# A change to a kernel

A Trainium2 kernel in Tile. Each change is traced through the code before it is run; then its result is given, and at the end why.

## The inputs

From the reference program:

~~~python
D_MODEL = 2048
BATCH = 1
SEQ = 512
DEPTH = 1
CHUNK = 64
LEFT_CHUNKS = 8
BAND = LEFT_CHUNKS + 1
D_MIX = D_MODEL
D_ATTN = D_MIX // 2
D_CONV = D_MIX - D_ATTN
HEAD_DIM = 64
N_HEADS = D_ATTN // HEAD_DIM
REL_CLIP = 256
N_REL = 2 * REL_CLIP + 1
CONV_WIDTH = 3
D_IN_PROJ = 3 * D_ATTN + 3 * D_CONV
N_GROUPS = 4
EXPERTS_PER_GROUP = 8
N_EXPERTS = N_GROUPS * EXPERTS_PER_GROUP
TOP_K_INNER = 2
D_EXPERT = 512
MOE_BLOCK = 128
EPS = 1e-6
NEG_INF = -1e30
kernel_name = "hymba_chunk_attn_shortconv_hiermoe"
_drawn_inputs = setup_inputs
def setup_inputs(seed: int = 0) -> dict:
    key = jax.random.key(seed)
    ks = jax.random.split(key, 18)
    f32 = jnp.float32
    nrm = lambda k, shape, sc: (jax.random.normal(k, shape, f32) * sc).astype(f32)
    return {
        "x": nrm(ks[0], (BATCH, SEQ, D_MODEL), 1.0),
        "norm1": 1.0 + nrm(ks[1], (DEPTH, D_MODEL), 0.02),
        "w_in": nrm(ks[2], (DEPTH, D_MODEL, D_IN_PROJ), D_MODEL ** -0.5),
        "rel_bias": nrm(ks[3], (DEPTH, N_HEADS, N_REL), 0.1),
        "conv_w": nrm(ks[4], (DEPTH, CONV_WIDTH, D_CONV), CONV_WIDTH ** -0.5),
        "g_out_attn": 1.0 + nrm(ks[5], (DEPTH, D_ATTN), 0.02),
        "g_out_conv": 1.0 + nrm(ks[6], (DEPTH, D_CONV), 0.02),
        "w_out": nrm(ks[7], (DEPTH, D_MIX, D_MODEL), D_MIX ** -0.5),
        "norm2": 1.0 + nrm(ks[8], (DEPTH, D_MODEL), 0.02),
        "w_router_group": nrm(ks[9], (DEPTH, D_MODEL, N_GROUPS), D_MODEL ** -0.5),
        "b_router_group": nrm(ks[10], (DEPTH, N_GROUPS), 0.01),
        "w_router_expert": nrm(ks[11], (DEPTH, D_MODEL, N_EXPERTS), D_MODEL ** -0.5),
        "b_router_expert": nrm(ks[12], (DEPTH, N_EXPERTS), 0.01),
        "w_gate": nrm(ks[13], (DEPTH, N_EXPERTS, D_MODEL, D_EXPERT), D_MODEL ** -0.5),
        "w_up": nrm(ks[14], (DEPTH, N_EXPERTS, D_MODEL, D_EXPERT), D_MODEL ** -0.5),
        "w_down": nrm(ks[15], (DEPTH, N_EXPERTS, D_EXPERT, D_MODEL), D_EXPERT ** -0.5),
        "norm_final": 1.0 + nrm(ks[16], (D_MODEL,), 0.02),
    }
def setup_inputs(seed=0):
    import zlib
    import numpy as np
    out = dict(_drawn_inputs(seed))
    spreads = {}
    factors = {'g_out_attn': 2.93,
     'g_out_conv': 3.88,
     'norm2': 2.875,
     'b_router_group': 6.654,
     'b_router_expert': 7.548,
     'norm_final': 2.907}
    for name, (base, spread) in spreads.items():
        noise = np.random.default_rng([zlib.crc32(name.encode()), seed]).standard_normal(out[name].shape)
        drawn = base * np.exp(spread * noise) if base else spread * noise
        out[name] = __import__('jax').numpy.asarray(drawn.astype(out[name].dtype))
    for name, factor in factors.items():
        out[name] = (out[name] * factor).astype(out[name].dtype)
    return out
~~~

## The kernel

This version passes the check below. Parts that the changes do not touch are left out, as marked.

~~~python
from contextlib import ExitStack
import numpy as np
import concourse.bass as bass
import concourse.tile as tile
from concourse import mybir
from concourse._compat import with_exitstack
from concourse.masks import make_identity
F32 = mybir.dt.float32
F32R = mybir.dt.float32r
BF = mybir.dt.bfloat16
I32 = mybir.dt.int32
AF = mybir.ActivationFunctionType
ALU = mybir.AluOpType
AX = mybir.AxisListType
PSUM = bass.MemoryType.PSUM
P = 128
S = 512
D = 2048
KT = D // P
NT = S // P
H = 16
DH = 64
NE = 32
NG = 4
EG = 8
SLOT = 64
NOV = 16
# ... lines 28 to 42 left out
def tile_hymba_moe_layer(ctx, tc, xr, xT, smalls, wr, nf, b3, wv, wt, wo, wgu, wd, out, dbg=None):
    nc = tc.nc
    dbg = dbg or {}
    def pool(stack, name, bufs=1, space=None, side="left"):
        kw = dict(name=name, bufs=bufs, reuse_waits="tile", side=side)
        if space is not None:
            kw["space"] = space
        return stack.enter_context(tc.tile_pool(**kw))
    cs = pool(ctx, "cs")
    sm = cs.tile([P, NSM], F32, name="sm")
    def smc(k):
        a, b = _OFF[k]
        return sm[:, a:b]
    ident = cs.tile([P, P], F32, name="ident")
    tri = cs.tile([P, P], BF, name="tri")
    onesb = cs.tile([P, P], BF, name="onesb")
# ... lines 59 to 62 left out
    sac = cs.tile([P, 2 * NT], F32, name="sac")
    ssq2 = cs.tile([P, NT, 4], F32, name="ssq2")
    rs2 = cs.tile([P, NT], F32, name="rs2")
    def rsqrt(dst, src, scale, w):
        nc.vector.tensor_scalar(dst, src, scale, EPS, ALU.mult, ALU.add)
        nc.gpsimd.tensor_tensor(dst, dst, mhalf[:, 0:w], ALU.pow)
# ... lines 69 to 75 left out
    dense = ExitStack()
# ... lines 77 to 129 left out
    def rstd1():
# ... lines 131 to 136 left out
        rp = psT.tile([P, S], F32, name="pst", tag="pst")
# ... lines 138 to 140 left out
    PASS = ((0, 0), (0, 1), (1, 0))
    fill = []
    def run_fill(n):
        for _ in range(min(n, len(fill))):
# ... lines 145 to 147 left out
    def proj_v(b):
        ps = [pp.tile([P, S], F32, name="pp", tag="pp") for _ in range(NT)]
        for c in range(4):
# ... lines 151 to 153 left out
            for hf in range(2):
                w = split_w(raw[:, 2 * hf:2 * hf + 2, :], [P, 2, S])
                for j in range(2):
                    kt = 4 * c + 2 * hf + j
# ... lines 158 to 165 left out
    def proj_t(hb, nfill=None):
        ps = [pp.tile([P, S], F32, name="pp", tag="pp") for _ in range(2)]
        raws = [load_w(wt[hb, c], [P, 8, 256]) for c in range(2)]
        ws = [split_w(raws[0][:, 0:4, :], [P, 4, 256])]
        for s4 in range(4):
# ... lines 171 to 174 left out
            for j in range(4):
                kt = 4 * s4 + j
# ... lines 177 to 225 left out
    def attention(g, L1, R1, R2):
        seq = []
        for c in range(2):
            ct = 2 * g + c
# ... lines 230 to 248 left out
    for g in range(4):
        L1, R1, R2 = [], [], []
        ps = proj_t(g, FR)
        for c in range(2):
            tmp = ap.tile([P, S], F32, name="tmp", tag="tmp", bufs=2)
# ... lines 254 to 261 left out
        ps = proj_t(4 + g, FR)
        drain_fill()
        for c in range(2):
            tmp = ap.tile([P, S], F32, name="tmp", tag="tmp", bufs=2)
            nc.vector.tensor_tensor(tmp, ps[c], rstdB, ALU.mult)
            for par in range(2):
                lo, hi = 64 * par, 64 * par + 64
                r1 = ap.tile([P, S], F32R, name="R1", tag="R1", bufs=4)
                r2 = ap.tile([P, S], F32R, name="R2", tag="R2", bufs=4)
                nc.scalar.copy(r1[0:64], tmp[lo:hi])
                nc.scalar.copy(r1[64:128], tmp[lo:hi])
                nc.vector.tensor_tensor(r2[0:64], tmp[lo:hi], r1[lo:hi].bitcast(F32), ALU.subtract)
                nc.vector.tensor_tensor(r2[64:128], tmp[lo:hi], r1[lo:hi].bitcast(F32), ALU.subtract)
                R1.append(r1)
                R2.append(r2)
        attention(g, L1, R1, R2)
    cw = smc("cw").rearrange("p (c w) -> p c w", c=8)
    for hb in range(4):
        us, ys = [], []
        ps = proj_t(8 + hb, FR)
        for c in range(2):
            u = ap.tile([P, S], F32, name="u", tag="u", bufs=2)
            nc.vector.tensor_tensor(u, ps[c], rstdB, ALU.mult)
            us.append(u)
        ps = proj_t(12 + hb, FR)
        for c in range(2):
            ct = 2 * hb + c
            z = ap.tile([P, S + 2], F32, name="z", tag="tmp", bufs=2)
# ... lines 290 to 292 left out
            nc.vector.tensor_tensor(cg, ps[c], rstdB, ALU.mult)
            nc.gpsimd.tensor_tensor(z[:, 2:S + 2], cg, us[c], ALU.mult)
            nc.scalar.activation(y, z[:, 2:S + 2], AF.Copy, scale=cw[:, ct, 2:3])
            nc.vector.scalar_tensor_tensor(y, z[:, 1:S + 1], cw[:, ct, 1:2], y, ALU.mult, ALU.add)
            nc.vector.scalar_tensor_tensor(y, z[:, 0:S], cw[:, ct, 0:1], y, ALU.mult, ALU.add)
            ys.append(y)
        ps = proj_t(16 + hb)
        for c in range(2):
            ct = 2 * hb + c
            bg = ap.tile([P, S], F32, name="bg", tag="pt", bufs=4)
            sq = ap.tile([P, S], F32, name="sqc", tag="pt", bufs=4)
            nc.vector.tensor_tensor(bg, ps[c], rstdB, ALU.mult)
            nc.gpsimd.tensor_tensor(CT[:, ct, :], bg, ys[c], ALU.mult)
            nc.scalar.activation(sq, CT[:, ct, :], AF.Square)
            nc.gpsimd.tensor_tensor(accC, accC, sq, ALU.add)
    attn.close()
    psA.close()
    phA.close()
    if "at" in dbg:
        nc.sync.dma_start(dbg["at"], AT)
        nc.sync.dma_start(dbg["ct"], CT)
    xp = pool(ctx, "xp")
    X = xp.tile([P, NT, D], F32, name="X")
    bt = pool(ctx, "bt")
    def load_b():
        for t in range(NT):
# ... lines 319 to 325 stand in the diff
    map_ = pool(mixAs, "map", side="right")
    mC, mA = [None] * 4, [None] * 4
    for pl, mm, nm in ((mcp, mC, "mC"), (map_, mA, "mA")):
        for c in (3, 2, 1, 0):
            mm[c] = (pl.tile([P, 2, S], F32R, name=f"{nm}h{c}"), pl.tile([P, 2, S], F32R, name=f"{nm}l{c}"))
    gout = smc("gout")
    psB = ExitStack()
    psR = pool(psB, "psR", bufs=1, space=PSUM, side="right")
    psL = pool(psB, "psL", bufs=1, space=PSUM, side="right")
    psPs = ExitStack()
    psP = pool(psPs, "psP", bufs=6, space=PSUM)
    def mix_split(src, mm, o, ct):
        g = gout[:, o + ct:o + ct + 1]
        hi, lo = (m[:, ct % 2, :] for m in mm[ct // 2])
        nc.scalar.activation(hi, src[:, ct, :], AF.Copy, scale=g)
        nc.vector.scalar_tensor_tensor(lo, src[:, ct, :], g, hi.bitcast(F32), ALU.mult, ALU.subtract)
    for ct in range(8):
        mix_split(AT, mA, 0, ct)
    def norms():
        sps = psR.tile([P, 2 * NT], F32, name="tr", tag="tr")
        for k, acc in enumerate((accA, accC)):
            for t in range(NT):
                nc.tensor.matmul(sps[:, 4 * k + t:4 * k + t + 1], acc[:, P * t:P * t + P], onesf,
                                 start=True, stop=True)
        nc.vector.tensor_copy(sac, sps)
        rsqrt(sac, sac, 1.0 / 1024, 8)
# ... lines 352 to 377 stand in the diff
    chunks = {}
    def load_e(src):
        n = nload[0]
        nload[0] += 1
        k = n if n < ONCE0 else n - ONCE0 + 100 if n < ONCE0 + 4 else (n - 4) % RING
        if k < 6:
            t = P3[:, 2048 * k:2048 * k + 2048]
        elif k >= 100:
            t = once[:, k - 100, :]
        else:
            t = er1.tile([P, 2048], F32, name="ew", tag="ew", bufs=RING - 6)
        nc.sync.dma_start(t, src)
        return t
    def prefetch(e, lo=0, hi=12):
        srcs = [wgu[e, c] for c in range(8)] + [wd[e, c] for c in range(4)]
        chunks.setdefault(e, []).extend(load_e(s) for s in srcs[lo:hi])
    def sumsq(db, t):
        junk = bt.tile([P, S], F32, name="junk", tag="junk", bufs=1)
        nc.scalar.activation(junk, X[:, t, S * db:S * db + S], AF.Square, accum_out=ssq2[:, t, db:db + 1])
    for db in range(3):
        out_half(db, 0, mA)
        out_half(db, 1, mC)
        for t in range(NT):
            sumsq(db, t)
        for q in range(4):
            kt = 4 * db + q
            tr = psR.tile([P, S], F32, name="tr", tag="tr")
            for t in range(NT):
                nc.tensor.transpose(tr[:, P * t:P * t + P], X[:, t, P * kt:P * kt + P], ident)
            xt = bt.tile([P, S], F32, name="x1T", tag="x1T", bufs=2)
            nc.scalar.copy(xt, tr)
            nc.tensor.matmul(lgp, wrr[:, kt, :], xt, start=kt == 0, stop=kt == 11)
        if db < 2:
            prefetch(0, 3 * db, 3 * db + 3)
    out_half(3, 0, mA)
    mixAs.close()
    accp = pool(ctx, "accp")
# ... lines 415 to 421 stand in the diff
    prefetch(0, 10, 12)
    prefetch(1, 0, 3)
# ... lines 424 to 519 stand in the diff
        def unit(kt):
            if kt % 4 == 0:
                box.append(psX.tile([P, 4, w], F32, name="xps", tag="gx", bufs=3))
            ps = box[-1]
            for t in range(NT):
                nc.tensor.matmul(ps[:, kt % 4, :], X[:, t, P * kt:P * kt + P], Sm[:, t, :],
                                 start=t == 0, stop=t == NT - 1)
            if kt % 4 == 3:
                nc.vector.tensor_tensor(xg[:, kt - 3:kt + 1, :], ps,
                                        g2b[:, kt - 3:kt + 1].unsqueeze(2).to_broadcast([P, 4, w]), ALU.mult)
        return xg, [lambda kt=kt: unit(kt) for kt in range(KT)]
    todo = []
    def run(n):
        for _ in range(min(n, len(todo))):
            todo.pop(0)()
    def gate_up(xg, offs, ch, nf_, pre=None):
        pss = [psX.tile([P, S], F32, name="gu", tag="gx", bufs=3) for _ in offs]
        for c in range(8):
            w = ch[c].rearrange("p (j g f) -> p j g f", j=2, g=2)
            if pre is not None:
                pre(c)
            for j in range(2):
                kt = 2 * c + j
                for o, ps in zip(offs, pss):
                    for g in range(2):
                        nc.tensor.matmul(ps[64 * g:64 * g + 64, :], xg[:, kt, o:o + SLOT], w[:, j, g, :],
                                         start=kt == 0, stop=kt == KT - 1)
            run(nf_ if isinstance(nf_, int) else nf_[c])
        return pss
    def act1(ps, rcol):
        sg = bt.tile([SLOT, S], F32, name="sg", tag="junk", bufs=1)
        a = bt.tile([SLOT, S], F32, name="a", tag="r1", bufs=1)
        nc.scalar.activation(sg, ps[0:64, :], AF.Silu, scale=rcol[0:64])
        nc.vector.scalar_tensor_tensor(a, ps[64:128, :], rcol[64:128], sg, ALU.mult, ALU.mult)
        return a
    def act2(a):
        tp = psM.tile([P, 4, SLOT], F32, name="mp", tag="cb", bufs=3)
        for f in range(4):
            nc.tensor.transpose(tp[:, f, :], a[:, P * f:P * f + P], ident[0:64, 0:64])
        aT = wk.tile([P, 4, SLOT], F32, name="aT", tag="aT", bufs=2)
        nc.scalar.copy(aT, tp)
        return aT
    def down(halves, ch, Yh, Yl, nf_, post=None):
        for db in range(4):
            w = ch[8 + db].rearrange("p (f c) -> p f c", f=4)
            for aT, wcol, r0 in halves:
                ps = psX.tile([P, 256], F32, name="dn", tag="dn", bufs=2)
# ... lines 567 to 570 left out
                for hh in range(2):
                    c0 = 512 * db + 256 * hh
                    src = ps[64 * hh:64 * hh + 64, :]
                    wc = wcol[64 * hh:64 * hh + 64]
                    nc.scalar.activation(Yh[r0:r0 + 64, c0:c0 + 256], src, AF.Copy, scale=wc)
                    nc.vector.scalar_tensor_tensor(Yl[r0:r0 + 64, c0:c0 + 256], src, wc,
                                                   Yh[r0:r0 + 64, c0:c0 + 256].bitcast(F32), ALU.mult, ALU.subtract)
            if post is not None:
                post(db)
            run(nf_)
    def gate_up_light(xg, o, ch, nf_, pre=None):
        ps = psX.tile([P, S], F32, name="gu", tag="gx", bufs=3)
        for c in range(8):
            w = ch[c].rearrange("p (j g f) -> p j g f", j=2, g=2)
            if pre is not None:
                pre(c)
            for j in range(2):
                for g in range(2):
                    r = 64 * j + 32 * g
                    nc.tensor.matmul(ps[r:r + 32, :], xg[:, 2 * c + j, o:o + 32], w[:, j, g, :],
                                     start=c == 0, stop=c == 7)
            run(nf_)
# ... lines 593 to 606 stand in the diff
            nc.tensor.transpose(tp[:, f, :], a[:, P * f:P * f + P], ident[0:32, 0:32])
        aT = wk.tile([P, 4, 32], F32, name="aTl", tag="aT", bufs=2)
        nc.scalar.copy(aT, tp)
        run(1)
        return aT
    def down_light(aT, ch, w32, Yh, Yl, r0, nf_, post=None):
        for dp in range(2):
            ps = psX.tile([P, 256], F32, name="dn", tag="dn", bufs=2)
            ws = [ch[8 + 2 * dp + b].rearrange("p (f c) -> p f c", f=4) for b in range(2)]
            for f in range(4):
                for k in range(4):
                    nc.tensor.matmul(ps[32 * k:32 * k + 32, :], aT[:, f, :],
                                     ws[k // 2][:, f, 256 * (k % 2):256 * (k % 2) + 256],
                                     start=f == 0, stop=f == 3)
            for k in range(4):
                c0 = 1024 * dp + 256 * k
                src, wc = ps[32 * k:32 * k + 32, :], w32[32 * k:32 * k + 32]
                nc.scalar.activation(Yh[r0:r0 + 32, c0:c0 + 256], src, AF.Copy, scale=wc)
                nc.vector.scalar_tensor_tensor(Yl[r0:r0 + 32, c0:c0 + 256], src, wc,
                                               Yh[r0:r0 + 32, c0:c0 + 256].bitcast(F32), ALU.mult, ALU.subtract)
            if post is not None:
# ... lines 628 to 630 left out
    def slot_t(Sm, w):
        tp = psM.tile([w, S], F32, name="mp", tag="cb", bufs=3)
        for t in range(NT):
            nc.tensor.transpose(tp[:, P * t:P * t + P], Sm[:, t, :], ident)
        ST = bt.tile([w, S], F32R, name="ST", tag="x1T", bufs=2)
        nc.vector.tensor_copy(ST, tp)
        return ST
    def comb(ST, Yh, Yl, w, t, db, base):
        sl = slice(S * db, S * db + S)
        cb = psM.tile([P, S], F32, name="cb", tag="cb", bufs=3)
        nc.tensor.matmul(cb, ST[:, P * t:P * t + P], Yh[0:w, sl], start=True, stop=False)
        nc.tensor.matmul(cb, ST[:, P * t:P * t + P], Yl[0:w, sl], start=False, stop=True)
        nc.vector.tensor_tensor(ACC[:, t, sl], base[:, t, sl], cb, ALU.add)
    def comb_units(Sm, Yh, Yl, w, base):
        box = []
        us = [lambda: box.append(slot_t(Sm, w))]
        for db in range(4):
# ... lines 648 to 660 stand in the diff
        r = rt([P, NT, 2, NE], f"rhs{k}")
        nc.vector.tensor_tensor(r[:, :, 0, :], OHk[k], wgt.unsqueeze(2).to_broadcast([P, NT, NE]), ALU.mult)
# ... lines 663 to 691 stand in the diff
    yp = pool(ctx, "yp")
    NV = NE + len(HEAVY)
    eidx, cap = smc("eidx"), smc("cap")
    key = rt([P, NE], "key", keep=True)
    rank = rt([P, NE], "rank", keep=True)
    perm = rt([P, NE], "perm", keep=True)
    npos = rt([P, NE], "npos", keep=True)
    xe = rt([P, NE], "xe", keep=True)
    xtot = rt([P, 1], "xtot", keep=True)
    ctl = rt([1, NE + 1], "ctl", I32, keep=True)
    ovi = rt([1, NOV], "ovi", I32, keep=True)
    RKv = rt([P, NT, NV], "RKv", keep=True)
    WRv = rt([P, 2, NV], "WRv", keep=True)
    W32 = rt([P, NE - LIGHT], "W32", keep=True)
    Wh = rt([P, NT, len(HEAVY), 2], "Wh", keep=True)
    ovt = None
    def sq3(ap2, a):
        return ap2.rearrange("p (a b) -> p a b", a=a)
    def pick(dst, m, row, sc, a):
        nc.vector.tensor_tensor(sc, m, row.unsqueeze(1).to_broadcast([P, a, NE]), ALU.mult)
        nc.vector.tensor_reduce(dst, sc, AX.X, ALU.add)
    def perm_matrix(m):
        nc.vector.tensor_tensor(m, rank.unsqueeze(1).to_broadcast([P, NE, NE]),
                                eidx.unsqueeze(2).to_broadcast([P, NE, NE]), ALU.is_equal)
    def order():
        ta = wk.tile([P, 2048], F32, name="ta", tag="xg", bufs=2)
        m, sc = sq3(ta[:, 0:1024], NE), sq3(ta[:, 1024:2048], NE)
        nc.vector.scalar_tensor_tensor(key, cnt, 32.0, smc("rev"), ALU.mult, ALU.add)
        nc.vector.tensor_tensor(sc, key.unsqueeze(1).to_broadcast([P, NE, NE]),
                                key.unsqueeze(2).to_broadcast([P, NE, NE]), ALU.is_gt)
        nc.vector.tensor_reduce(rank, sc, AX.X, ALU.add)
# ... lines 723 to 725 left out
        for t in range(NT):
            pick(RKv[:, t, 0:NE], m, RK[:, t, :], sc, NE)
        for k in range(2):
            pick(WRv[:, k, 0:NE], m, WR[:, k, :], sc, NE)
        for j, h in enumerate(HEAVY):
            nc.vector.tensor_scalar(RKv[:, :, NE + j:NE + j + 1], RKv[:, :, h:h + 1], -float(SLOT), None, ALU.add)
            sch = sq3(ta[:, 1024:1024 + NT * NE], NT)
            nc.vector.tensor_tensor(sch, wtok, m[:, h:h + 1, :].to_broadcast([P, NT, NE]), ALU.mult)
            nc.vector.tensor_reduce(Wh[:, :, j, 0:1], sch, AX.X, ALU.add)
            nc.vector.tensor_copy(Wh[:, :, j, 1:2], rs2.unsqueeze(2))
# ... lines 736 to 738 left out
        pick(npos, m, cnt, sc, NE)
        sc7 = ta[:, 1024:1024 + NE * 8].rearrange("p (a b) -> p a b", a=NE)
        nc.vector.tensor_tensor(npos, npos, cap, ALU.subtract)
        nc.vector.tensor_tensor(sc7, npos.unsqueeze(2).to_broadcast([P, NE, 8]),
                                smc("thr").unsqueeze(1).to_broadcast([P, NE, 8]), ALU.is_gt)
        nc.vector.tensor_reduce(xe, sc7, AX.X, ALU.add)
        nc.vector.tensor_reduce(xtot, xe, AX.X, ALU.add)
        nc.vector.tensor_copy(ctl[:, NE:NE + 1], xtot[0:1, :])
    def slot_values(dst, rkcol, vals):
        rm = bt.tile([P, NT, 2, SLOT], F32, name="rm", tag="r1", bufs=1)
        for d in range(2):
            nc.vector.tensor_tensor(rm[:, :, d, :], iota1.unsqueeze(1).to_broadcast([P, NT, SLOT]),
                                    rkcol.to_broadcast([P, NT, SLOT]), ALU.is_equal)
        lp = psM.tile([P, 2], F32, name="mp", tag="cb", bufs=3)
        for t in range(NT):
            nc.tensor.matmul(lp, rm[:, t, :, :], vals[:, t, :], start=t == 0, stop=t == NT - 1)
        nc.vector.tensor_copy(dst, lp)
    def ytile():
        Yh = yp.tile([P, D], F32R, name="Yh", tag="Yh", bufs=1)
        Yl = yp.tile([P, D], F32R, name="Yl", tag="Yl", bufs=1)
# ... lines 759 to 765 stand in the diff
        cmp = sq3(ta[:, 0:1024], NE)
        EO, df = sq3(ta[:, 1024:1536], NOV), sq3(ta[:, 1536:2048], NOV)
        ge, mo = sq3(tb[:, 0:512], NOV), sq3(tb[:, 512:1024], NOV)
        st, ob, eo, wp = tb[:, 1024:1056], tb[:, 1056:1072], tb[:, 1072:1088], tb[:, 1088:1120]
        sc = sq3(tb[:, 0:1024], NE)
        nc.vector.tensor_tensor(cmp, eidx.unsqueeze(1).to_broadcast([P, NE, NE]),
                                eidx.unsqueeze(2).to_broadcast([P, NE, NE]), ALU.is_lt)
        pick(st, cmp, xe, cmp, NE)
        oi = eidx[:, 0:NOV].unsqueeze(2).to_broadcast([P, NOV, NE])
        nc.vector.tensor_tensor(df, oi, st.unsqueeze(1).to_broadcast([P, NOV, NE]), ALU.subtract)
        nc.vector.tensor_tensor(EO, df, xe.unsqueeze(1).to_broadcast([P, NOV, NE]), ALU.is_lt)
        nc.vector.tensor_scalar(ge, df, 0.0, None, ALU.is_ge)
        nc.vector.tensor_tensor(EO, EO, ge, ALU.mult)
        nc.vector.scalar_tensor_tensor(df, df, float(SLOT), cap.unsqueeze(1).to_broadcast([P, NOV, NE]),
                                       ALU.mult, ALU.add)
        nc.vector.tensor_tensor(df, df, EO, ALU.mult)
        nc.vector.tensor_reduce(ob, df, AX.X, ALU.add)
        pick(eo, EO, perm, df, NOV)
        nc.vector.tensor_copy(ovi, eo[0:1, :])
        for t in range(NT):
            pick(RKo[:, t, :], EO, RKv[:, t, 0:NE], mo, NOV)
            nc.vector.tensor_tensor(RKo[:, t, :], RKo[:, t, :], ob, ALU.subtract)
        perm_matrix(cmp)
        for t in range(NT):
            pick(wp, cmp, wtok[:, t, :], sc, NE)
            pick(Wo[:, t, :], EO, wp, mo, NOV)
    def overflow_block():
        e = nc.sync.value_load(ovi[0:1, 0:1], min_val=0, max_val=NE - 1)
        RKo, Wo, tmp = (sq3(ovt[:, k, :], NT) for k in range(3))
        rhs_o = sq3(ovt[:, 3, 0:2 * NT], NT)
        So = select(RKo[:, :, 0:1], 1)
        xo, us = gather_units(So, SLOT)
# ... lines 798 to 800 left out
        nc.vector.tensor_copy(rhs_o[:, :, 1:2], rs2.unsqueeze(2))
        wro = wk.tile([P, 2], F32, name="wro", tag="wro", bufs=1)
        slot_values(wro, RKo[:, :, 0:1], rhs_o)
        ch = [load_e(wgu[bass.ds(e, 1), c].rearrange("o p f -> (o p) f")) for c in range(8)]
        ps, = gate_up(xo, (0,), ch, 0)
# ... lines 806 to 809 left out
        for u in comb_units(So, Yh, Yl, SLOT, ACC):
            u()
        for arr in (RKo, Wo):
            nc.vector.tensor_copy(tmp[:, :, 0:NOV - 1], arr[:, :, 1:NOV])
            nc.vector.tensor_copy(arr[:, :, 0:NOV - 1], tmp[:, :, 0:NOV - 1])
        tmpi = wk.tile([1, NOV], I32, name="shi", tag="shi", bufs=1)
        nc.vector.tensor_copy(tmpi[:, 0:NOV - 1], ovi[:, 1:NOV])
        nc.vector.tensor_copy(ovi[:, 0:NOV - 1], tmpi[:, 0:NOV - 1])
    def overflow():
        nblk = nc.values_load(ctl[0:1, NE:NE + 1], min_val=0, max_val=NOV - 1,
# ... lines 820 to 835 left out
    def pump(n):
        used[0] += n
        while nload[0] < 12 * len(loads):
# ... lines 839 to 849 left out
            src = wgu[e, c] if c < 8 else wd[e, c - 8]
# ... lines 851 to 860 left out
    def rcol(c):
# ... lines 862 to 864 left out
    def rows(p):
        n = len(units[p])
        Sm = select(vcols(units[p]), n, P // n)
# ... lines 868 to 870 left out
    def step(p):
        nonlocal cur, prev, nfb
        c0, c1 = units[p][:2]
        Sm, xg, gu_ = cur
        cur = None
# ... lines 876 to 879 left out
        if p and not last and not late(p + 1):
            cur = rows(p + 1)
            todo.extend(cur[2])
        Yh, Yl = ytile()
        pre = None
        if p and late(p):
            def pre(c):
                if c % 2 == 0:
                    for u in gu_[2 * c:2 * c + 4]:
                        u()
        if len(units[p]) == 4:
            for i, c in enumerate(units[p]):
                ps = gate_up_light(xg, 32 * i, chunks[c], 1, None if i else pre)
                pump(8)
                aT = act_light(ps, rcol(c))
                down_light(aT, chunks[c], W32[:, c - LIGHT:c - LIGHT + 1], Yh, Yl, 32 * i, 1)
                pump(4)
        elif heavy:
            ps0, ps1 = gate_up(xg, (0, SLOT), chunks[c0], 2)
            pump(8)
            run(1)
            aTs = [act2(act1(ps, rcol(c))) for ps, c in ((ps0, c0), (ps1, c1))]
            down([(aTs[0], wcol(c0), 0), (aTs[1], wcol(c1), SLOT)], chunks[c0], Yh, Yl, 0)
            pump(4)
        else:
            if p == 0:
                ps = ps_first
            else:
                ps, = gate_up(xg, (0,), chunks[c0], (2, 2, 2, 2, 2, 2, 1, 1), pre)
            pump(8)
            if p:
                run(5)
                aT = act2(act1(ps, rcol(c0)))
            else:
                aT = act2(act1(ps, WR[:, 1, 0:1]))
                order()
                cur = rows(1)
                todo.extend(cur[2])
            down([(aT, wcol(c0) if p else WR[:, 0, 0:1], 0)], chunks[c0], Yh, Yl, 1 if p else 0)
            pump(4)
            if last:
                run(len(todo))
                nfb = wk.tile([P, D], F32, name="nfb", tag="xg", bufs=2)
                nc.scalar.dma_start(nfb, nf.to_broadcast([P, D]))
                ST = slot_t(Sm, 2 * SLOT)
            ps, = gate_up(xg, (SLOT,), chunks[c1], (1, 1, 1, 1, 1, 1, 1, 0) if p else 2)
            pump(8)
            run(len(todo))
            aT = act2(act1(ps, rcol(c1)))
            def finish(db):
                for t in range(NT):
                    comb(ST, Yh, Yl, 2 * SLOT, t, db, ACC)
                    sumsq_f(t, db)
            down([(aT, wcol(c1), SLOT)], chunks[c1], Yh, Yl, 0, finish if last else None)
            pump(4)
# ... lines 935 to 949 stand in the diff
    for t in range(NT):
        nc.vector.scalar_tensor_tensor(ACC[:, t, :], ACC[:, t, :], rsf[:, t:t + 1], nfb, ALU.mult, ALU.mult)
        nc.sync.dma_start(out[:, t, :], ACC[:, t, :])
def _layout(inputs):
    f = np.float32
    g = {k: np.asarray(v) for k, v in inputs.items()}
    x = g["x"][0]
    A = {}
    A["xr"] = x.reshape(NT, P, D).transpose(1, 0, 2)
    A["xT"] = x.T.reshape(KT, P, S).transpose(1, 0, 2)
    def col(v):
        return v.reshape(-1, P).T
    rb = np.concatenate([g["b_router_group"][0], g["b_router_expert"][0]])
    cst = {
        "g1": col(g["norm1"][0]),
        "gout": np.concatenate([col(g["g_out_attn"][0]), col(g["g_out_conv"][0])], axis=1),
        "g2": col(g["norm2"][0]),
        "cw": g["conv_w"][0].reshape(3, 8, P).transpose(2, 1, 0).reshape(P, 24),
        "rb": np.broadcast_to(rb, (P, 36)),
        "iota1": np.broadcast_to(np.arange(1, 65, dtype=f), (P, 64)),
        "desc": np.broadcast_to(np.arange(8, 0, -1, dtype=f), (P, 8)),
# ... lines 971 to 976 left out
    A["smalls"] = np.concatenate([cst[k] for k, _ in _COLS], axis=1)
    wr = np.concatenate([g["w_router_group"][0], g["w_router_expert"][0], np.zeros((D, 28), f)], axis=1)
    A["wr"] = wr.reshape(KT, P, 64).transpose(1, 0, 2)
    A["nf"] = g["norm_final"].reshape(1, D)
# ... lines 981 to 992 left out
    A["wd"] = g["w_down"][0].reshape(NE, 4, P, 4, S).transpose(0, 3, 2, 1, 4).reshape(NE, 4, P, D)
    return {k: np.ascontiguousarray(v, dtype=v.dtype) for k, v in A.items()}
_INS = ["xr", "xT", "smalls", "wr", "nf", "b3", "wv", "wt", "wo", "wgu", "wd"]
def kernel(**inputs):
# ... lines 997 to 1002 left out
    for name in _INS:
        a = A[name]
        arrays[f"in_{name}_dram"] = a
        args.append(nc.dram_tensor(f"in_{name}_dram", a.shape, mybir.dt.from_np(a.dtype), kind="ExternalInput").ap())
    args.append(nc.dram_tensor("out_0_dram", (P, NT, D), F32, kind="ExternalOutput").ap())
# ... lines 1008 to 1012 left out
~~~

## The check

Each version is built for the chip and then run in the instruction-level simulator with its race detector on. The run must end, and the outputs must be finite and agree with the reference within bounds. A version can fail by a data race, a semaphore race, a deadlock, NaN or inf, wrong values, a read of memory that it has not written, or a refusal by the build. The simulator fills memory that was never written with NaN and refuses most reads of bytes that still belong to an earlier tile. Tile gives a tile its slot at its first write; tiles of one tag take their slots in the order in which the code first writes them, while other ready work may be reordered; a deadlock over slots is found when the kernel is built.

## Change 1, to the kernel above

~~~diff
--- before.py
+++ after.py
@@ -319,7 +319,7 @@
             nc.sync.dma_start(X[:, t, :], xr[:, t, :])
         nc.sync.dma_start(wrr, wr)
         nc.vector.tensor_tensor(wrr, wrr, smc("g2").unsqueeze(2).to_broadcast([P, KT, 64]), ALU.mult)
-    wrr = bt.tile([P, KT, 64], F32, name="wrr", tag="wrr", bufs=1)
+    wrr = pool(dense, "wrrp", side="right").tile([P, KT, 64], F32, name="wrr", tag="wrr", bufs=1)
     mixCs = ExitStack()
     mcp = pool(mixCs, "mcp", side="right")
     mixAs = ExitStack()
@@ -352,26 +352,37 @@
         for ct in range(8):
             mix_split(CT, mC, 8, ct)
     lgp = psL.tile([64, S], F32, name="lgp", tag="lg")
-    def out_half(db, k, m):
+    def out_half(db, k, m, tail=None):
         ps = [psP.tile([P, S], F32, name="po", tag="po") for _ in range(NT)]
         raws = [load_w(wo[db, 2 * k + c], [P, 4, S]) for c in range(2)]
         ws = [split_w(raws[0][:, 0:2, :], [P, 2, S])]
+        def prods(t, ct):
+            for n, (a, bb) in enumerate(PASS):
+                nc.tensor.matmul(ps[t], m[ct // 2][a][:, ct % 2, P * t:P * t + P], ws[ct // 2][bb][:, ct % 2, :],
+                                 start=ct == 0 and n == 0, stop=ct == 7 and n == 2)
+        def add(t):
+            xs = X[:, t, S * db:S * db + S]
+            nc.vector.scalar_tensor_tensor(xs, ps[t], sac[:, 4 * k + t:4 * k + t + 1], xs, ALU.mult, ALU.add)
         for s2 in range(4):
             if s2 < 3:
                 o = 2 * ((s2 + 1) % 2)
                 ws.append(split_w(raws[(s2 + 1) // 2][:, o:o + 2, :], [P, 2, S]))
-            for j in range(2):
-                ct = 2 * s2 + j
-                for t in range(NT):
-                    for n, (a, bb) in enumerate(PASS):
-                        nc.tensor.matmul(ps[t], m[ct // 2][a][:, ct % 2, P * t:P * t + P], ws[s2][bb][:, j, :],
-                                         start=ct == 0 and n == 0, stop=ct == 7 and n == 2)
+            if tail is None or s2 < 2:
+                for ct in (2 * s2, 2 * s2 + 1):
+                    for t in range(NT):
+                        prods(t, ct)
             if db == 0 and k == 0 and s2 == 0:
                 norms()
                 load_b()
         for t in range(NT):
-            xs = X[:, t, S * db:S * db + S]
-            nc.vector.scalar_tensor_tensor(xs, ps[t], sac[:, 4 * k + t:4 * k + t + 1], xs, ALU.mult, ALU.add)
+            if tail is not None:
+                prods(t, 4)
+                prods(t, 5)
+                tail(t, 0)
+                prods(t, 6)
+                prods(t, 7)
+                tail(t, 1)
+            add(t)
     er1 = None
     once = None
     nload = [0]
@@ -415,7 +426,60 @@
     ACC = accp.tile([P, NT, D], F32, name="ACC")
     once = ACC
     prefetch(0, 6, 10)
-    out_half(3, 1, mC)
+    rp = pool(ctx, "rp")
+    lgT = bt.tile([64, S], F32, name="lgT", tag="r1", bufs=1)
+    nc.scalar.copy(lgT, lgp)
+    lps = psR.tile([P, NT, 64], F32, name="lps", tag="tr")
+    lg = rp.tile([P, NT, 36], F32, name="lg")
+    gsel = rp.tile([P, NT, 4], F32, name="gsel")
+    oo = [rp.tile([P, NT, 8], F32, name=f"o{k}") for k in range(2)]
+    mm = [rp.tile([P, NT], F32, name=f"m{k}") for k in range(3)]
+    OH = rp.tile([P, NT, NE], BF, name="OH")
+    xts = {}
+    def x1_rows(t):
+        sumsq(3, t)
+        nc.vector.tensor_reduce(rs2[:, t:t + 1], ssq2[:, t, :], AX.X, ALU.add)
+        rsqrt(rs2[:, t:t + 1], rs2[:, t:t + 1], 1.0 / D, 1)
+        tr = psP.tile([P, 4, P], F32, name="tr3", tag="po")
+        for q in range(4):
+            nc.tensor.transpose(tr[:, q, :], X[:, t, P * (12 + q):P * (13 + q)], ident)
+        xts[t] = bt.tile([P, 4, P], F32, name="x1T", tag="x1T", bufs=2)
+        nc.vector.tensor_copy(xts[t][:, 0:2, :], tr[:, 0:2, :])
+        nc.scalar.copy(xts[t][:, 2:4, :], tr[:, 2:4, :])
+    def first_max(o, m, src, n):
+        v = rp.tile([P, 1], F32, name="v", tag="v", bufs=4)
+        nc.vector.tensor_reduce(m, src, AX.X, ALU.max)
+        nc.vector.scalar_tensor_tensor(o, src, m, smc("desc")[:, 8 - n:8], ALU.is_equal, ALU.mult)
+        nc.vector.tensor_reduce(v, o, AX.X, ALU.max)
+        nc.vector.tensor_scalar(o, o, v, None, ALU.is_equal)
+    def route(t):
+        nc.tensor.matmul(lps[:, t, :], lgT[:, P * t:P * t + P], ident[0:64, 0:64], start=True, stop=False)
+        for q in range(4):
+            nc.tensor.matmul(lps[:, t, :], xts[t][:, q, :], wrr[:, 12 + q, :], start=False, stop=q == 3)
+        l = lg[:, t, :]
+        nc.vector.scalar_tensor_tensor(l, lps[:, t, 0:36], rs2[:, t:t + 1], smc("rb"), ALU.mult, ALU.add)
+        gs, o1, o2 = gsel[:, t, :], oo[0][:, t, :], oo[1][:, t, :]
+        first_max(gs, mm[0][:, t:t + 1], l[:, 0:4], 4)
+        em = rp.tile([P, 4, 8], F32, name="em", tag="em", bufs=2)
+        es = rp.tile([P, 2, 8], F32, name="es", tag="es", bufs=2)
+        nc.vector.tensor_tensor(em, l[:, 4:36].rearrange("p (g e) -> p g e", g=4),
+                                gs.unsqueeze(2).to_broadcast([P, 4, 8]), ALU.mult)
+        nc.vector.tensor_reduce(es[:, 0, :], em.rearrange("p g e -> p e g"), AX.X, ALU.add)
+        first_max(o1, mm[1][:, t:t + 1], es[:, 0, :], 8)
+        nc.vector.scalar_tensor_tensor(es[:, 1, :], o1, -3e38, es[:, 0, :], ALU.mult, ALU.add)
+        first_max(o2, mm[2][:, t:t + 1], es[:, 1, :], 8)
+        ob = rp.tile([P, 8], F32, name="ob", tag="ob", bufs=2)
+        nc.vector.tensor_tensor(ob, o1, o2, ALU.add)
+        nc.vector.tensor_tensor(OH[:, t, :].rearrange("p (g e) -> p g e", g=4),
+                                gs.unsqueeze(2).to_broadcast([P, 4, 8]),
+                                ob.unsqueeze(1).to_broadcast([P, 4, 8]), ALU.mult)
+    def tail(t, h):
+        if t:
+            (route if h else x1_rows)(t - 1)
+    with tc.manual_schedule(engines={mybir.EngineType.PE}):
+        out_half(3, 1, mC, tail)
+        x1_rows(NT - 1)
+        route(NT - 1)
     mixCs.close()
     dense.close()
     er1 = pool(ctx, "er1", side="right")
@@ -424,96 +488,62 @@
     wk = pool(ctx, "wk")
     rstack = ExitStack()
     rtp = pool(rstack, "rtp")
-    lgT = rtp.tile([64, S], F32, name="lgT")
-    nc.scalar.copy(lgT, lgp)
-    lg3 = psP.tile([64, S], F32, name="lg3", tag="po")
-    for t in range(NT):
-        tr = psP.tile([P, 4, P], F32, name="tr3", tag="po")
-        for q in range(4):
-            nc.tensor.transpose(tr[:, q, :], X[:, t, P * (12 + q):P * (13 + q)], ident)
-        xt = bt.tile([P, 4, P], F32, name="x1T", tag="x1T", bufs=2)
-        sumsq(3, t)
-        if t < 2:
-            sq_last = nc.scalar.copy(xt, tr)
-        else:
-            nc.vector.tensor_copy(xt, tr)
-        for q in range(4):
-            nc.tensor.matmul(lg3[:, P * t:P * t + P], wrr[:, 12 + q, :], xt[:, q, :],
-                             start=q == 0, stop=q == 3)
-        nc.vector.tensor_tensor(lgT[:, P * t:P * t + P], lgT[:, P * t:P * t + P], lg3[:, P * t:P * t + P], ALU.add)
     psPs.close()
+    psX = pool(ctx, "psX", space=PSUM)
+    if "lg" in dbg:
+        nc.sync.dma_start(dbg["lg"], lg)
     def rt(shape, name, dt=F32, keep=False):
         return (wk if keep else rtp).tile(shape, dt, name=name)
-    lps = psR.tile([P, NT, 64], F32, name="tr", tag="tr")
-    for t in range(NT):
-        nc.tensor.transpose(lps[:, t, :], lgT[:, P * t:P * t + P], ident[0:64, 0:64])
-    nc.vector.tensor_reduce(rs2, ssq2, AX.X, ALU.add)
-    rsqrt(rs2, rs2, 1.0 / D, NT)
-    lg = rt([P, NT, 36], "lg")
-    for t in range(NT):
-        nc.vector.scalar_tensor_tensor(lg[:, t, :], lps[:, t, 0:36], rs2[:, t:t + 1], smc("rb"), ALU.mult, ALU.add)
-    if "lg" in dbg:
-        nc.sync.dma_start(dbg["lg"], lg)
-    def first_max(src, n, nm):
-        m = rt([P, NT], nm + "m")
-        o = rt([P, NT, n], nm + "o")
-        d = smc("desc")[:, 8 - n:8].unsqueeze(1).to_broadcast([P, NT, n])
-        v = rt([P, NT], nm + "v")
-        nc.vector.tensor_reduce(m, src, AX.X, ALU.max)
-        nc.vector.tensor_tensor(o, src, m.unsqueeze(2).to_broadcast([P, NT, n]), ALU.is_equal)
-        nc.vector.tensor_tensor(o, o, d, ALU.mult)
-        nc.vector.tensor_reduce(v, o, AX.X, ALU.max)
-        nc.vector.tensor_tensor(o, o, v.unsqueeze(2).to_broadcast([P, NT, n]), ALU.is_equal)
-        return o, m
-    gl = lg[:, :, 0:4]
-    gsel, gm = first_max(gl, 4, "g")
-    gd = rt([P, NT, 4], "gd")
-    gs = rt([P, NT], "gs")
-    nc.vector.tensor_tensor(gd, gl, gm.unsqueeze(2).to_broadcast([P, NT, 4]), ALU.subtract)
-    nc.scalar.activation(gd, gd, AF.Exp)
-    nc.vector.tensor_reduce(gs, gd, AX.X, ALU.add)
-    em = rt([P, NT, 4, 8], "em")
-    es = rt([P, NT, 8], "es")
-    nc.vector.tensor_tensor(em, lg[:, :, 4:36].rearrange("p t (g e) -> p t g e", g=4),
-                            gsel.unsqueeze(3).to_broadcast([P, NT, 4, 8]), ALU.mult)
-    nc.vector.tensor_reduce(es, em.rearrange("p t g e -> p t e g"), AX.X, ALU.add)
-    o1, m1 = first_max(es, 8, "a")
-    es2 = rt([P, NT, 8], "es2")
-    nc.vector.scalar_tensor_tensor(es2, o1, -3e38, es, ALU.mult, ALU.add)
-    o2, m2 = first_max(es2, 8, "b")
-    w1 = rt([P, NT], "w1")
-    w2 = rt([P, NT], "w2")
-    nc.vector.tensor_tensor(w2, m2, m1, ALU.subtract)
-    nc.scalar.activation(w2, w2, AF.Exp)
-    nc.vector.scalar_tensor_tensor(w1, w2, 1.0, gs, ALU.add, ALU.mult)
-    nc.vector.reciprocal(w1, w1)
-    nc.vector.tensor_tensor(w2, w2, w1, ALU.mult)
-    OHk = []
-    for k, o in enumerate((o1, o2)):
-        oh = rt([P, NT, 4, 8], f"oh{k}")
-        nc.vector.tensor_tensor(oh, gsel.unsqueeze(3).to_broadcast([P, NT, 4, 8]),
-                                o.unsqueeze(2).to_broadcast([P, NT, 4, 8]), ALU.mult)
-        OHk.append(oh.rearrange("p t g e -> p t (g e)"))
-    OH = rt([P, NT, NE], "OH", BF)
-    nc.vector.tensor_tensor(OH, OHk[0], OHk[1], ALU.add)
-    rkp = psL.tile([P, NT, NE], F32, name="rkp", tag="lg")
-    nc.tensor.matmul(rkp, tri, OH, start=True, stop=False)
-    for t in range(NT - 1):
-        nc.tensor.matmul(rkp[:, t + 1:NT, :], onesb, OH[:, t:t + 1, :].to_broadcast([P, NT - 1 - t, NE]),
-                         start=False, stop=t == NT - 2)
-    rk = rt([P, NT, NE], "rk")
-    RK = rt([P, NT, NE], "RK", keep=True)
-    nc.vector.tensor_copy(rk, rkp)
-    nc.vector.scalar_tensor_tensor(RK, rk, 1.0, OH, ALU.add, ALU.mult)
     iota1 = smc("iota1")
     g2b = smc("g2")
-    psX = pool(ctx, "psX", space=PSUM)
     def select(rkcols, n, w=SLOT):
         Sm = wk.tile([P, NT, n * w], F32, name="Sm", tag="Sm", bufs=2)
         nc.vector.tensor_tensor(Sm.rearrange("p t (e s) -> p t e s", e=n),
                                 iota1[:, 0:w].unsqueeze(1).unsqueeze(1).to_broadcast([P, NT, n, w]),
                                 rkcols.unsqueeze(3).to_broadcast([P, NT, n, w]), ALU.is_equal)
         return Sm
+    rkp = psL.tile([P, NT, NE], F32, name="rkp", tag="lg")
+    RK = rt([P, NT, NE], "RK", keep=True)
+    Sm = wk.tile([P, NT, 2 * SLOT], F32, name="Sm", tag="Sm", bufs=2)
+    xg = wk.tile([P, KT, 2 * SLOT], F32, name="xg", tag="xg", bufs=2)
+    def first_gather(pss, k0, t):
+        for i, ps in enumerate(pss):
+            for q in range(4):
+                kt = k0 + 4 * i + q
+                nc.tensor.matmul(ps[:, q, :], X[:, t, P * kt:P * kt + P], Sm[:, t, :], start=t == 0, stop=t == NT - 1)
+            if t == NT - 1:
+                kt = k0 + 4 * i
+                nc.vector.tensor_tensor(xg[:, kt:kt + 4, :], ps,
+                                        g2b[:, kt:kt + 4].unsqueeze(2).to_broadcast([P, 4, P]), ALU.mult)
+    with tc.manual_schedule(engines={mybir.EngineType.PE}):
+        xps = [psX.tile([P, 4, P], F32, name="xps", tag="gx", bufs=3) for _ in range(2)]
+        for t in range(NT):
+            for u in range(t):
+                nc.tensor.matmul(rkp[:, t, :], onesb, OH[:, u, :], start=u == 0, stop=False)
+            nc.tensor.matmul(rkp[:, t, :], tri, OH[:, t, :], start=t == 0, stop=True)
+            nc.vector.scalar_tensor_tensor(RK[:, t, :], rkp[:, t, :], 1.0, OH[:, t, :], ALU.add, ALU.mult)
+            nc.vector.tensor_tensor(Sm[:, t, :].rearrange("p (e s) -> p e s", e=2),
+                                    iota1.unsqueeze(1).to_broadcast([P, 2, SLOT]),
+                                    RK[:, t, 0:2].unsqueeze(2).to_broadcast([P, 2, SLOT]), ALU.is_equal)
+            first_gather(xps, 0, t)
+    gs = rt([P, NT], "gs")
+    gd = rt([P, NT, 4], "gd")
+    w1 = rt([P, NT], "w1")
+    w2 = rt([P, NT], "w2")
+    nc.vector.tensor_tensor(gd, lg[:, :, 0:4], mm[0].unsqueeze(2).to_broadcast([P, NT, 4]), ALU.subtract)
+    nc.scalar.activation(gd, gd, AF.Exp)
+    nc.vector.tensor_reduce(gs, gd, AX.X, ALU.add)
+    nc.vector.tensor_tensor(w2, mm[2], mm[1], ALU.subtract)
+    nc.scalar.activation(w2, w2, AF.Exp)
+    nc.vector.scalar_tensor_tensor(w1, w2, 1.0, gs, ALU.add, ALU.mult)
+    nc.vector.reciprocal(w1, w1)
+    nc.vector.tensor_tensor(w2, w2, w1, ALU.mult)
+    OHk = []
+    for k, o in enumerate(oo):
+        oh = rt([P, NT, 4, 8], f"oh{k}")
+        nc.vector.tensor_tensor(oh, gsel.unsqueeze(3).to_broadcast([P, NT, 4, 8]),
+                                o.unsqueeze(2).to_broadcast([P, NT, 4, 8]), ALU.mult)
+        OHk.append(oh.rearrange("p t g e -> p t (g e)"))
     def gather_units(Sm, w):
         xg = wk.tile([P, KT, w], F32, name="xg", tag="xg", bufs=2)
         box = []
@@ -593,14 +623,14 @@
         return ps
     def act_light(ps, rcol):
         g2 = bt.tile([SLOT, S], F32, name="g2t", tag="x1T", bufs=2)
-        gs_ = bt.tile([32, 2, S], F32, name="gsum", tag="wrr", bufs=1)
+        gs_ = bt.tile([32, S], F32, name="gsum", tag="x1T", bufs=2)
         sg = bt.tile([32, S], F32, name="sg", tag="junk", bufs=1)
         a = bt.tile([32, S], F32, name="a", tag="r1", bufs=1)
         nc.scalar.copy(g2, ps[64:128, :])
-        nc.vector.tensor_tensor(gs_[:, 0, :], ps[0:32, :], g2[0:32, :], ALU.add)
-        nc.vector.tensor_tensor(gs_[:, 1, :], ps[32:64, :], g2[32:64, :], ALU.add)
-        nc.scalar.activation(sg, gs_[:, 0, :], AF.Silu, scale=rcol[0:32])
-        nc.vector.scalar_tensor_tensor(a, gs_[:, 1, :], rcol[0:32], sg, ALU.mult, ALU.mult)
+        nc.vector.tensor_tensor(gs_, ps[0:32, :], g2[0:32, :], ALU.add)
+        nc.vector.tensor_tensor(a, ps[32:64, :], g2[32:64, :], ALU.add)
+        nc.scalar.activation(sg, gs_, AF.Silu, scale=rcol[0:32])
+        nc.vector.scalar_tensor_tensor(a, a, rcol[0:32], sg, ALU.mult, ALU.mult)
         tp = psM.tile([P, 4, 32], F32, name="mp", tag="cb", bufs=3)
         run(2)
         for f in range(4):
@@ -648,13 +678,6 @@
             for t in range(NT):
                 us.append(lambda t=t, db=db: comb(box[0], Yh, Yl, w, t, db, base))
         return us
-    Sm = select(RK[:, :, 0:2], 2)
-    xg, gu_ = gather_units(Sm, 2 * SLOT)
-    def first(c):
-        if c % 2 == 0:
-            for u in gu_[2 * c:2 * c + 4]:
-                u()
-    ps_first, = gate_up(xg, (0,), chunks[0], 0, first)
     wtok = rt([P, NT, NE], "wtok", keep=True)
     rhs = []
     for k, wgt in enumerate((w1, w2)):
@@ -663,29 +686,42 @@
         nc.vector.tensor_tensor(r[:, :, 1, :], OHk[k], rs2.unsqueeze(2).to_broadcast([P, NT, NE]), ALU.mult)
         rhs.append(r)
     nc.vector.tensor_tensor(wtok, rhs[0][:, :, 0, :], rhs[1][:, :, 0, :], ALU.add)
-    lps2 = psR.tile([P, 2, NE], F32, name="tr", tag="tr")
-    for k in range(2):
-        tmp = rt([P, NT, NE], f"rt{k}")
-        rr = rt([P, NT], f"rr{k}")
-        nc.vector.tensor_tensor(tmp, OHk[k], RK, ALU.mult)
-        nc.vector.tensor_reduce(rr, tmp, AX.X, ALU.add)
-        rm = rtp.tile([P, NT, 2, SLOT], F32, name="rm", tag="rm", bufs=1)
-        for d in range(2):
-            nc.vector.tensor_tensor(rm[:, :, d, :], iota1.unsqueeze(1).to_broadcast([P, NT, SLOT]),
-                                    rr.unsqueeze(2).to_broadcast([P, NT, SLOT]), ALU.is_equal)
-        for t in range(NT):
-            nc.tensor.matmul(lps2, rm[:, t, :, :], rhs[k][:, t, :, :],
-                             start=k == 0 and t == 0, stop=k == 1 and t == NT - 1)
     WR = rt([P, 2, NE], "WR", keep=True)
-    nc.vector.tensor_copy(WR, lps2)
+    cnt = rt([P, NE], "cnt", keep=True)
+    def counts():
+        cntp = psL.tile([P, NE], F32, name="cntp", tag="lg")
+        for t in range(NT):
+            nc.tensor.matmul(cntp, onesb, OH[:, t, :], start=t == 0, stop=t == NT - 1)
+        nc.vector.tensor_copy(cnt, cntp)
+    def slots():
+        lps2 = psR.tile([P, 2, NE], F32, name="tr", tag="tr")
+        for k in range(2):
+            tmp = rt([P, NT, NE], f"rt{k}")
+            rr = rt([P, NT], f"rr{k}")
+            nc.vector.tensor_tensor(tmp, OHk[k], RK, ALU.mult)
+            nc.vector.tensor_reduce(rr, tmp, AX.X, ALU.add)
+            rm = rtp.tile([P, NT, 2, SLOT], F32, name="rm", tag="rm", bufs=1)
+            for d in range(2):
+                nc.vector.tensor_tensor(rm[:, :, d, :], iota1.unsqueeze(1).to_broadcast([P, NT, SLOT]),
+                                        rr.unsqueeze(2).to_broadcast([P, NT, SLOT]), ALU.is_equal)
+            for t in range(NT):
+                nc.tensor.matmul(lps2, rm[:, t, :, :], rhs[k][:, t, :, :],
+                                 start=k == 0 and t == 0, stop=k == 1 and t == NT - 1)
+        nc.vector.tensor_copy(WR, lps2)
+    def first(c):
+        if c in (2, 4):
+            ps = psX.tile([P, 4, P], F32, name="xps", tag="gx", bufs=3)
+            for t in range(NT):
+                first_gather([ps], 4 * c // 2 + 4, t)
+        if c == 1:
+            counts()
+        if c == 5:
+            slots()
+    with tc.manual_schedule(engines={mybir.EngineType.PE}):
+        ps_first, = gate_up(xg, (0,), chunks[0], 0, first)
     if "wrd" in dbg:
         nc.sync.dma_start(dbg["wrd"], WR)
         nc.sync.dma_start(dbg["RK"], RK)
-    cntp = psL.tile([P, NE], F32, name="cntp", tag="lg")
-    for t in range(NT):
-        nc.tensor.matmul(cntp, onesb, OH[:, t, :], start=t == 0, stop=t == NT - 1)
-    cnt = rt([P, NE], "cnt", keep=True)
-    nc.vector.tensor_copy(cnt, cntp)
     rstack.close()
     psB.close()
     psM = pool(ctx, "psM", space=PSUM, side="right")
@@ -759,7 +795,7 @@
         return Yh, Yl
     def overflow_tables():
         nonlocal ovt
-        ovt = bt.tile([P, 4, NT * NOV], F32, name="ovt", tag="wrr", bufs=1)
+        ovt = bt.tile([P, 4, NT * NOV], F32, name="ovt", tag="ovt", bufs=1)
         RKo, Wo = (sq3(ovt[:, k, :], NT) for k in range(2))
         ta = yp.tile([P, D], F32, name="ta", tag="Yh", bufs=1)
         tb = yp.tile([P, D], F32, name="tb", tag="Yl", bufs=1)
@@ -935,15 +971,12 @@
         run(len(todo))
         if not last:
             prev = (Sm, Yh, Yl)
-    cur = (Sm, xg, gu_)
+    cur = (Sm, xg, [])
     for p in range(len(units)):
         if cur is None:
             cur = rows(p)
-        if p == 0:
+        with tc.manual_schedule(engines={mybir.EngineType.PE}):
             step(p)
-        else:
-            with tc.manual_schedule(engines={mybir.EngineType.PE}):
-                step(p)
     overflow()
     nc.vector.tensor_reduce(rsf, ssf, AX.X, ALU.add)
     rsqrt(rsf, rsf, 1.0 / D, NT)
~~~

### Trace

1. Hunks in order.
 - `wrr` moves from `bt` to a right-side pool in `dense`.
 - `out_half` gains `tail`, and ct 4 to 7 run per token tile.
 - Routing is done per tile: new pool `rp`, `lgT` on tag "r1", `lps` on psR "tr", `tr3` on psP "po", x1T with bufs=2.
 - Batched routing is removed, and psX opens earlier.
 - `rkp` ranks are computed per t, and `first_gather` fills two `xps` banks with t outermost.
 - `act_light`: `gsum` moves from tag "wrr" to "x1T" (bufs=2), and `a` serves as the up buffer.
 - `counts`, `slots` and `first` run inside the first gate_up.
 - `ovt` gets its own tag.
 - `step(0)` becomes PE-manual.

2. `wrr`: its last read is `wrr[:, 12 + q, :]` in `route(3)`. `dense.close()` follows that, and mixAs and mixCs were opened later and close earlier, so the right side stays last-in first-out. The space: `bt` loses 4096 bytes, `wrrp` gains 4096, `ovt` adds 4*64*4 = 1024, and `rp` adds about 2 KiB before `dense` closes. The total needs lines that are left out, so it is not formed.

3. `out_half(3, 1, mC, tail)`: s2=0 and 1 run ct 0..3 for all t, with ws[2] and ws[3] split meanwhile. ct 4..7 then use `ws[ct // 2]`, so two split tiles live at once, no more than "one in use, one being split" before. Is X complete for the transposes? At t=1, `x1_rows(0)` comes after `add(0)`; after the loop, `x1_rows(3)` follows `add(3)`. Psum "po" has 6 slots: four ps, then tr3(0) and tr3(1). tr3(2) is written after `add(0)` has freed ps[0]. Nothing circles here.

4. `route`: per t, one start=True matmul of `lgT` against the identity, then four accumulating matmuls into 64 columns, stop at q=3. Each t's group ends before the next start clears the bank's bits, and clearing leaves data in place, so earlier columns survive. Shapes are [64,128]ᵀ by [64,64], then [128,128]ᵀ by [128,64]. `lps` takes the "tr" slot after the db=2 copies. `ssq2[:, t, :]` has all four entries written before the reduce.

5. `first_max`: (src == m)*desc, then the max, then equality, on [P,n] with [P,1] scalars; legal on VectorE. `desc[:, 4:8]` is 4..1, as before. OH is gs*(o1+o2), 0 or 1, exact in bf16. `rkp[:, t]` is the sum of onesb·OH[u] for u<t plus tri·OH[t], the old value, and each t's group is finished before the next starts.

6. `first_gather`, by hand. `xps` is [P,4,128] F32, 2048 bytes: one bank.
 - t=0: q=0 start=True clears the bank's bits and sets columns 0..127. q=1 start=True clears them all again and sets 128..255. q=2 and q=3 do the same. After t=0 only q=3's bits are set.
 - t=1, start=False: q=0,1,2 find clear bits and overwrite, dropping the t=0 sum; q=3 adds.
 - t=2 and t=3 add.
 The Trainium skill's PSUM page says a start matmul clears the whole 2 KiB bank over the quadrants written, and that a second open group there makes the first overwrite its partial sum without an error. The old `unit(kt)` finished all t for one kt before the next, so it was immune. Here three quarters of the features of the first 128 tokens are lost for experts 0 and 1, in every group of four kt. On a chip the values are finite and wrong. `first` repeats the pattern for k0=8 and 12.

7. First gate_up: "gx" has 3 slots, taken by xps, xps and gu. The third xps at c=2 reuses the first, evacuated by VectorE. `counts` takes "lg" after the RK reads of `rkp`; `slots` takes "tr" after the `lg` reads of `lps`. k0=8 arrives before c=4 needs kt 8, and 12 arrives before c=6. No hang at this place.

8. `act_light`: who holds x1T? `g2` is one tile, `gs_` now a second, and `ST` of `slot_t` is also `tag="x1T", bufs=2`. Is an ST alive here? `prev = (Sm, Yh, Yl)` defers combination to the next step. Lines 876-879 are left out, but no other place printed in `step` issues prev's combination, and todo drains with `run(len(todo))` at each step's end. `comb_units` makes 1 + 16 = 17 units, the first creating ST, the last reading it.

9. Light step, first unit i=0, taking the comb units first in `todo`: `gate_up_light(..., 1)` runs 8 units, so slot_t plus 7 combs. ST holds one slot with 9 readers left. `nc.scalar.copy(g2, ...)` takes the other. `tensor_tensor(gs_, ps[0:32, :], g2[0:32, :])` must write a third tile while reading g2. g2's slot cannot free, since this very instruction reads it. ST's slot frees after 9 more combs: `run(2)` issues two, then PE's fixed order has `nc.tensor.transpose(tp[:, f, :], a[...])`, and `a` needs `sg`, which needs `gs_`. The other 7 combs stand behind those transposes.

10. Could another order save it? `with tc.manual_schedule(engines={mybir.EngineType.PE})` keeps PE in code order. With gathers first in todo instead, ST would be alive at the second act_light: 13 units by the end of unit 0, 21 after the next gate_up, so slot_t plus 4 combs done and 12 left. The same circle appears. Formerly `gsum` had the "wrr" slot, so ST and g2 fitted in two.

11. `a` written by one add, then read and rewritten by the STT in place: same elements, ordered by Tile. `ovt` at its own tag is written by `overflow_tables` before `overflow_block` reads it. `step(0)`: rows(1)'s xg is first written during the second gate_up, after `ta` of `order()` is done.

12. Ranking: the slot circle of step 9 is expected while the kernel is built, before any value exists; it rests on the hidden lines queueing prev's combs. The fault of step 6 is certain but would show only in a run. The forecast is a deadlock over x1T slots, with the fault of step 6 as the second possibility.

Verdict before the run: it deadlocks (chance of passing: 4 in 100).

### Result

The version deadlocked.

~~~text
DeadlockException: Deadlock detected!
Tile Sm_7325 (needed by I-7326, InstTensorTensor from kernel.py::501) is waiting for a slot of tag 'Sm' (without tag= or offset=, a tile's tag is its name) of pool 'wk' (bufs=2); all of that tag's slots are held by Sm_6123, Sm_6380.
Tile gsum_6473 (needed by I-6477, InstTensorTensor from kernel.py::630) is waiting for a slot of tag 'x1T' of pool 'bt' (bufs=2); all of that tag's slots are held by ST_6395, g2t_6472.
Tile ew_6558 (needed by I-6559, InstDMACopy from kernel.py::400) is waiting for a slot of tag 'ew' (without tag= or offset=, a tile's tag is its name) of pool 'er1' (bufs=5); all of that tag's slots are held by ew_6371, ew_6373, ew_6375, ew_6453, ew_6464.
If the tiles on a line above must be live at the same time, raise bufs= for their tag or give some of them another tag.
  line 1041, in kernel: with _tile.TileContext(nc) as tc:
~~~

## Trying a fix

Steps 8 and 9 found it: gsum_6473 of I-6477 waits on 'x1T', held by ST_6395 and g2t_6472; the Sm and ew waits likely follow. The gate sum needs no x1T slot, so `sg` can hold it. Step 6's bank clearing in `first_gather` also needs mending.

~~~diff
--- before.py
+++ after.py
@@ -511,5 +511,6 @@
             for q in range(4):
                 kt = k0 + 4 * i + q
-                nc.tensor.matmul(ps[:, q, :], X[:, t, P * kt:P * kt + P], Sm[:, t, :], start=t == 0, stop=t == NT - 1)
+                nc.tensor.matmul(ps[:, q, :], X[:, t, P * kt:P * kt + P], Sm[:, t, :],
+                                 start=t == 0 and q == 0, stop=t == NT - 1 and q == 3)
             if t == NT - 1:
                 kt = k0 + 4 * i
@@ -624,11 +625,10 @@
     def act_light(ps, rcol):
         g2 = bt.tile([SLOT, S], F32, name="g2t", tag="x1T", bufs=2)
-        gs_ = bt.tile([32, S], F32, name="gsum", tag="x1T", bufs=2)
         sg = bt.tile([32, S], F32, name="sg", tag="junk", bufs=1)
         a = bt.tile([32, S], F32, name="a", tag="r1", bufs=1)
         nc.scalar.copy(g2, ps[64:128, :])
-        nc.vector.tensor_tensor(gs_, ps[0:32, :], g2[0:32, :], ALU.add)
+        nc.vector.tensor_tensor(sg, ps[0:32, :], g2[0:32, :], ALU.add)
         nc.vector.tensor_tensor(a, ps[32:64, :], g2[32:64, :], ALU.add)
-        nc.scalar.activation(sg, gs_, AF.Silu, scale=rcol[0:32])
+        nc.scalar.activation(sg, sg, AF.Silu, scale=rcol[0:32])
         nc.vector.scalar_tensor_tensor(a, a, rcol[0:32], sg, ALU.mult, ALU.mult)
         tp = psM.tile([P, 4, 32], F32, name="mp", tag="cb", bufs=3)
~~~

ST and g2 again fill exactly two x1T slots, and the Silu runs in place on `sg` without another byte of SBUF. In each xps bank one start clears the bits; the other three column blocks then overwrite at t=0, and later tiles add. The PE order is manual, so the start stays first. The remaining risk is a second fault behind the deadlock, in left-out overflow or pump lines or in the per-tile routing. Chance of passing: 80 in 100.

The patched version passed the check.

The pass confirms that the patch, not run on a chip, cures the slot circle. It gives up the separate `gsum` tile: the gate sum and the Silu now share `sg`, whose "junk" slot is taken earlier. A tag of its own for `gsum`, where space allows, would be another place to mend. No run tested the `first_gather` hunk alone, so its need is not proven by a run.

## Why change 1 failed

The deciding rule is in the check's text and in the message: a tile takes its slot at its first write, and that write waits until a slot of its tag is free. Before the change `gsum` took the slot of the tag "wrr", outside x1T, so `ST` and `g2` fitted in the two slots of x1T.

The second fault has its rule in the Trainium skill's PSUM page: a start matmul clears the written-bits of the whole bank over the quadrants it writes, so groups interleaved in one bank and quadrant cannot each have a start of their own. One cure, where the groups use disjoint columns as here, is a single start on the first matmul issued there.

On a chip. The build stops while the instructions are being ordered, so no program exists and nothing reaches a chip.

The trace in hindsight. Steps 8 to 10 decided it, and they hold. The recount agrees: 1 + 16 = 17 units, 8 issued leaves 9 combs, `run(2)` leaves 7. With the gathers first, 13 units are issued if the left-out end of `down_light` runs one unit for each `dp`, then 21, hence 12 left.

How `todo` is filled stood on left-out lines; the message confirms that a live `ST` met `g2t`. Which light unit it was is not stated. The space total in step 2 stayed unformed, but the patched version was built.

Step 6 named a second fault, which the first run never reached. The patched version removes it together with the first, so no run shows it.

To carry over. When a temporary moves to a shared tag, count every tile of that tag live at its first write, including one whose readers are queued behind this result on an engine kept in code order.
